# A change to a kernel

A Trainium2 kernel in Tile for eight cores. Each change is traced through the code before it is run; then its result is given, and at the end why.

## The inputs

From the reference program:

~~~python
D_MODEL = 2048
BATCH = 1
SEQ = 256
DEPTH = 1
N_META = 16
HEAD_DIM = 64
RWKV_HEADS = 16
RWKV_WIDTH = RWKV_HEADS * HEAD_DIM
FOX_HEADS = 16
FOX_WIDTH = FOX_HEADS * HEAD_DIM
DECAY_LORA = 96
AAA_LORA = 96
GATE_LORA = 256
D_FF = -(-8 * D_MODEL // (3 * 256)) * 256
Q_BLOCK = 128
RMS_EPS = 1e-6
GN_EPS = 64e-5
ATTN_SCALE = HEAD_DIM ** -0.5
RWKV_SPLITS = (RWKV_WIDTH, 2 * RWKV_WIDTH, 3 * RWKV_WIDTH,
               3 * RWKV_WIDTH + DECAY_LORA, 3 * RWKV_WIDTH + DECAY_LORA + AAA_LORA)
RWKV_COLS = 3 * RWKV_WIDTH + DECAY_LORA + AAA_LORA + GATE_LORA
FOX_SPLITS = (FOX_WIDTH, 2 * FOX_WIDTH, 3 * FOX_WIDTH)
FOX_COLS = 3 * FOX_WIDTH + FOX_HEADS
N_IN = RWKV_COLS + FOX_COLS + 2 * D_MODEL
kernel_name = 'hybrid_rwkv7_fox_meta_gated_block'
F32 = jnp.float32
_drawn_inputs = setup_float32
def setup_float32(seed: int = 0) -> dict:
    key = jax.random.key(0)
    ks = jax.random.split(key, 24)
    nrm = lambda k, shape, scale: jax.random.normal(k, shape, F32) * scale
    Dp = DEPTH
    return {
        'x': nrm(ks[0], (BATCH, SEQ, D_MODEL), 1.0),
        'meta_tokens': nrm(ks[1], (N_META, D_MODEL), 1.0),
        'norm1_g': 1.0 + nrm(ks[2], (Dp, D_MODEL), 0.05),
        'w_in': nrm(ks[3], (Dp, D_MODEL, N_IN), D_MODEL ** -0.5),
        'rwkv_mu': jax.random.uniform(ks[4], (Dp, RWKV_COLS), F32, 0.0, 1.0),
        'rwkv_w0': jax.random.uniform(ks[5], (Dp, RWKV_WIDTH), F32, -5.0, -1.0),
        'rwkv_w2': nrm(ks[6], (Dp, DECAY_LORA, RWKV_WIDTH), 0.5 * DECAY_LORA ** -0.5),
        'rwkv_a0': nrm(ks[7], (Dp, RWKV_WIDTH), 0.1),
        'rwkv_a2': nrm(ks[8], (Dp, AAA_LORA, RWKV_WIDTH), 0.5 * AAA_LORA ** -0.5),
        'rwkv_g2': nrm(ks[9], (Dp, GATE_LORA, RWKV_WIDTH), GATE_LORA ** -0.5),
        'rwkv_k_k': 0.85 + nrm(ks[10], (Dp, RWKV_WIDTH), 0.05),
        'rwkv_k_a': 1.0 + nrm(ks[11], (Dp, RWKV_WIDTH), 0.05),
        'rwkv_r_k': nrm(ks[12], (Dp, RWKV_HEADS, HEAD_DIM), 0.1),
        'rwkv_gn_w': 1.0 + nrm(ks[13], (Dp, RWKV_WIDTH), 0.05),
        'rwkv_gn_b': nrm(ks[14], (Dp, RWKV_WIDTH), 0.01),
        'fox_q_norm_g': 1.0 + nrm(ks[15], (Dp, HEAD_DIM), 0.05),
        'fox_k_norm_g': 1.0 + nrm(ks[16], (Dp, HEAD_DIM), 0.05),
        'fox_f_bias': jax.random.uniform(ks[17], (Dp, FOX_HEADS), F32, 1.0, 4.0),
        'w_branch_a': nrm(ks[18], (Dp, RWKV_WIDTH, D_MODEL), RWKV_WIDTH ** -0.5),
        'w_branch_b': nrm(ks[19], (Dp, FOX_WIDTH, D_MODEL), FOX_WIDTH ** -0.5),
        'w_o': nrm(ks[20], (Dp, D_MODEL, D_MODEL), D_MODEL ** -0.5),
        'norm2_g': 1.0 + nrm(ks[21], (Dp, D_MODEL), 0.05),
        'w_gate_up': nrm(ks[22], (Dp, D_MODEL, 2 * D_FF), D_MODEL ** -0.5),
        'w_down': nrm(ks[23], (Dp, D_FF, D_MODEL), D_FF ** -0.5),
    }
def setup_float32(seed=0):
    import zlib
    import numpy as np
    out = dict(_drawn_inputs(seed))
    spreads = {}
    factors = {'rwkv_w2': 6.449,
     'rwkv_a0': 4.238,
     'rwkv_k_k': 21.54,
     'rwkv_k_a': 3.464,
     'rwkv_gn_w': 3.502,
     'rwkv_gn_b': 28.693,
     'fox_q_norm_g': 7.979,
     'fox_k_norm_g': 5.95}
    for name, (base, spread) in spreads.items():
        noise = np.random.default_rng([zlib.crc32(name.encode()), seed]).standard_normal(out[name].shape)
        drawn = base * np.exp(spread * noise) if base else spread * noise
        out[name] = __import__('jax').numpy.asarray(drawn.astype(out[name].dtype))
    for name, factor in factors.items():
        out[name] = (out[name] * factor).astype(out[name].dtype)
    return out
def setup_inputs():
    return {k: jnp.asarray(v).astype(jnp.bfloat16) for k, v in setup_float32(0).items()}
~~~

## The kernel

This version passes the check below. Parts that the changes do not touch are left out, as marked.

~~~python
import ml_dtypes
import numpy as np
import concourse.bass as bass
from concourse import mybir
BF = mybir.dt.bfloat16
HF = mybir.dt.float16
F32 = mybir.dt.float32
ACT = mybir.ActivationFunctionType
ALU = mybir.AluOpType
AX = mybir.AxisListType
GROUPS = [list(range(8))]
ALL = ("core_a", "core_b", "hbm")
D = 2048
L = 272
KD = 16
DFF = 5632
FH = 704
C_R, C_K, C_V, C_LORA = 0, 1024, 2048, 3072
C_FQ, C_FK, C_FV, C_F, C_G = 3520, 4544, 5568, 6592, 6608
EXPC = float(np.exp(-0.5)) * 0.5
SEG = [(0, 16, 0), (16, 128, 17), (144, 128, 146)]
def input_shard_spec():
    return {
        "rwkv_w0": (None, ALL), "rwkv_w2": (None, None, ALL), "rwkv_a0": (None, ALL),
        "rwkv_a2": (None, None, ALL), "rwkv_g2": (None, None, ALL), "rwkv_k_k": (None, ALL),
        "rwkv_k_a": (None, ALL), "rwkv_r_k": (None, ALL, None), "rwkv_gn_w": (None, ALL),
        "rwkv_gn_b": (None, ALL), "w_branch_a": (None, None, ALL), "w_branch_b": (None, None, ALL),
        "w_o": (None, None, ALL), "norm2_g": (None, ALL), "w_down": (None, None, ALL),
        "x": (None, ALL, None),
    }
# ... lines 31 to 45 left out
def kernel(tc, ins, outs):
# ... lines 47 to 57 left out
    with ExitStack() as es:
# ... lines 59 to 64 left out
        def T(name, shape, dt=BF):
            return sb.tile(shape, dt, name=name)
        TP = T
        def PZ(shape=(128, 272), dt=F32):
            return psz.tile(list(shape), dt, name="z")
        def PW(shape=(128, 512), dt=F32):
            return psw.tile(list(shape), dt, name="w")
        def PM(shape=(128, 512), dt=F32):
            return psm.tile(list(shape), dt, name="m")
        def PT(shape=(128, 512), dt=F32):
            return pst.tile(list(shape), dt, name="t")
        mm = nc.tensor.matmul
        V, A, G = nc.vector, nc.scalar, nc.gpsimd
        LNEXP, TANH = "natural_log_exp_and_others", "exp_and_others"
# ... lines 79 to 81 left out
        def nosync(i, before):
            tc.add_manual_dep(i.ins, before.ins.name, mybir.DependencyInfo(
                mybir.DependencyClass.NoSync, mybir.DependencyReason.DATA), reason="table order")
        def rsqrt(out, in_, scale=1.0, eps=None, behind=None):
            n = in_.shape[0]
            if eps is None:
                ln = A.activation(out, in_, ACT.Ln, scale=scale)
            else:
                ln = A.activation(out, in_, ACT.Ln, scale=scale, bias=epst[0:n, eps:eps + 1])
            if behind is not None:
                nosync(ln, behind)
            return A.activation(out, out, ACT.Exp, scale=-0.5)
        e2 = tc.sbuf_pool(name="e2", bufs=1)
        e2_ = e2.__enter__()
        def T2(name, shape, dt=BF):
            return e2_.tile(shape, dt, name=name)
# ... lines 98 to 102 left out
        def T(name, shape, dt=BF):
            return wp_.tile(shape, dt, name=name)
        def after(dma, trig):
            tc.add_manual_dep(dma.ins, trig.ins.name, mybir.DependencyInfo(
                mybir.DependencyClass.Sync, mybir.DependencyReason.SCHED_ONLY), reason="send first")
# ... lines 108 to 110 left out
        def warm(n):
            p = PM((128, 256))
            for i in range(n):
                mm(p[:], ident, cb[:, 0:256], start=True, stop=True)
# ... lines 115 to 124 left out
        def wload(name, c0, n, k0=0, k1=KD):
            t = wt[name]
            d = nc.sync.dma_start(out=t[:, k0:k1, :], in_=win[0, :, bass.ds(c0, n)].rearrange("(k p) m -> p k m", p=128)[:, k0:k1, :])
            return t, d
# ... lines 129 to 140 left out
        def vload(j, n):
            t, r = (vecB, j - 3) if j < 7 else (vec, j - 7)
            nc.sync.dma_start(out=t[r:r + 1, :], in_=ins[n][0:1, :])
        vload(3, "rwkv_w0")
# ... lines 145 to 172 left out
        def gather(out, in_, pattern="R p f -> S p R f"):
            s = next(sems)
            inc = cc.remote_dma_broadcast_einops(out, in_, remote_sem=s, repeat=pattern)
            t = cc.last_trigger
            cc.wait_inc(s, inc, acquire=[out])
            return t
# ... lines 179 to 221 left out
        for i in range(8):
            o_ = xT[:, 2 * i:2 * i + 2, 16:272].rearrange("p k (r t) -> p k r t", r=8)
            i_ = xA[:].rearrange("p r (k t) -> p k r t", t=32)[:, 2 * i:2 * i + 2, :, :]
            if i in (2, 5):
                A.activation(o_, i_, ACT.Copy)
            else:
                V.tensor_copy(o_, i_)
        w_k, d = wload("w_k", pid * 128 + C_K, 128, 4, KD)
# ... lines 230 to 237 left out
        def proj(w, c0, m, t0=0, t1=L):
            p = PZ((m, t1 - t0))
            for k in range(KD):
                mm(p[:], w[:, k, c0:c0 + m], xT[:, k, t0:t1], start=(k == 0), stop=(k == KD - 1))
            return p
        def shifted(name, w, c0, m, j, out=None, p=None, dve=False):
            p = (proj(w, c0, m) if p is None else p)[0:m, :]
            t = T(name, [m, L], F32)
            if dve:
                V.tensor_scalar(t[:], p[:], om[0:m, j:j + 1], None, ALU.mult)
            else:
                A.activation(t[:], p[:], ACT.Copy, scale=om[0:m, j:j + 1])
            o_ = t if out is None else out
            fin_i = V.scalar_tensor_tensor(o_[:, 1:L], p[:, 0:L - 1], svA[0:m, j:j + 1], t[:, 1:L], ALU.mult, ALU.add)
            if out is not None:
# ... lines 253 to 300 left out
        def S(j, p0=0, p1=128):
            return sv[p0:p1, j:j + 1]
# ... lines 303 to 354 left out
        A.activation(zr[:], pr[:], ACT.Copy, scale=om[:, 0:1])
        def E3(e, off):
            return e[:, 17:275].rearrange("p (c t) -> p c t", c=2)[:, :, off:off + 128]
        def X3(x, p=slice(0, 128)):
            return x[p, 16:272].rearrange("p (c t) -> p c t", c=2)
# ... lines 360 to 363 left out
        def ab(c):
            c0, c1 = 144 * c, 144 + 128 * c
            V.scalar_tensor_tensor(kb[:, c0:c1], ag[:, c0:c1], S(5), rn[:, c0:c1], ALU.mult, ALU.mult)
            V.tensor_tensor(arc[:, c, 0, :], zE[:, c, :], rn[:, c1 - 128:c1], ALU.mult)
            return V.tensor_tensor(bt[:, c1 - 128:c1], kb[:, c1 - 128:c1], E3(Em, 1)[:, c, :], ALU.mult)
        def rc(c):
            z0, c1 = 144 * c or 1, 144 + 128 * c
            V.scalar_tensor_tensor(zr[:, z0:c1], pr[:, z0 - 1:c1 - 1], svA[:, 0:1], zr[:, z0:c1], ALU.mult, ALU.add)
            V.tensor_tensor(arc[:, c, 1, :], zr[:, c1 - 128:c1], E3(Ep, 1)[:, c, :], ALU.mult)
# ... lines 373 to 391 left out
        def filler():
            def piece(w, c0, t0=0, t1=L):
                p = PZ((128, t1 - t0))
                for k in range(KD):
                    mm(p[:], w[:, k, c0:c0 + 128], xT[:, k, t0:t1], start=(k == 0), stop=(k == KD - 1))
                    yield p
            def squares(p):
                n = p.shape[1]
                s = wk.tile([128, L], BF, name="fsq")
                A.activation(s[:, 0:n], p[:], ACT.Square)
                c = wk.tile([128, L], F32, name="fpc")
                V.tensor_copy(c[:, 0:n], p[:])
                return s[:, 0:n], c
            def rstd(s):
                n = s.shape[1]
                pm = PZ((128, n))
                mm(pm[:], bdm, s, start=True, stop=True)
                r = wk.tile([128, L], F32, name="frs")
                marks["ln"] = rsqrt(r[:, 0:n], pm[:], 1.0, 0, pre6)
                return r
# ... lines 412 to 463 left out
            def gate(i, b=None):
                w = (w_ga, w_gb)[i // 2]
                ts = slice(0, 256) if b is None else slice(128 * b, 128 * b + 128)
                for p in piece(w, 128 * (i % 2), 16 + ts.start, 16 + ts.stop):
                    yield
                if "tanh" in marks:
                    tc.keep_in_program_order(A.activation(th[:, i, ts], p[:], ACT.Tanh, scale=0.5))
                else:
                    (V.tensor_copy if i % 2 else A.copy)(gz[:, i, ts], p[:])
                    marks["gz"].append((i, ts))
            pe = {}
            def scores(h, b):
                nk = 144 + 128 * b
                p = (PM if b else PT)((128, L))
                mm(p[:, 0:nk], qT[:, 128 * b:128 * b + 128], kpd[:, h, 0:nk], start=True, stop=False)
                mm(p[:, 0:nk], selt[:, h, :], chl[:, 0:nk], start=False, stop=False)
                mm(p[:, nk - 128:nk], ident, neg, start=False, stop=True)
                nmx, sm = T(f"nmx{h}{b}", [128, 1], F32), T(f"sm{h}{b}", [128, 1], F32)
                V.tensor_reduce(nmx[:], p[:, 0:nk], AX.X, ALU.max, negate=True)
                pe[h, b] = T(f"pe{h}{b}", [128, L])
                A.activation(pe[h, b][:, 0:nk], p[:, 0:nk], ACT.Exp, bias=nmx[:], accum_out=sm[:])
                V.reciprocal(sm[:], sm[:])
                V.tensor_scalar(pe[h, b][:, 0:nk], pe[h, b][:, 0:nk], sm[:], None, ALU.mult)
            def mix(h):
                PTc0, PTc1, PTm = T(f"PTc0{h}", [128, 256]), T(f"PTc1{h}", [128, 128]), T(f"PTm{h}", [16, 256])
                pT = (PM if h else PT)((128, 640), BF)
                for b in range(2):
                    pn_ = pe[h, b]
# ... lines 492 to 495 left out
                if h:
                    A.activation(PTc0[:], pT[:, 0:256], ACT.Copy)
                    A.activation(PTc1[:], pT[:, 256:384], ACT.Copy)
                    A.activation(PTm[:], pT[0:16, 384:640], ACT.Copy)
                else:
                    V.tensor_copy(PTc0[:], pT[:, 0:256])
                    V.tensor_copy(PTc1[:], pT[:, 256:384])
                    V.tensor_copy(PTm[:], pT[0:16, 384:640])
                return PTc0, PTc1, PTm
            def apply(po, h, PTc0, PTc1, PTm):
                ph = slice(64 * h, 64 * h + 64)
                mm(po[ph, :], fvt[1][:, ph], PTc0[:], start=True, stop=False)
                mm(po[ph, 128:256], fvt[2][:, ph], PTc1[:], start=False, stop=False)
                mm(po[ph, :], fvt[0][:, ph], PTm[:], start=False, stop=True)
            def some(g, n):
                for _ in range(n):
                    if next(g, 1) == 1:
                        return
                    yield
# ... lines 515 to 544 left out
        def F(n):
            for _ in range(n):
                u = next(fill_, None)
                if isinstance(u, str):
                    return u
        def late_vectors():
            pv = PT((128, 7), BF)
            nc.tensor.transpose(pv[:], vec[:], ident[0:7, 0:7])
            A.activation(sv[:, 7:14], pv[:], ACT.Copy)
            nosync(V.tensor_copy(sv[64:128, 12:14], sv[0:64, 12:14]), marks["late"])
            V.tensor_scalar(gq[:], S(12), 0.125, None, ALU.mult)
# ... lines 556 to 558 left out
        def bcm(m):
            return m.rearrange("p (a f) -> p a f", a=1).to_broadcast([128, 2, 128])
        def half(c):
            H = (0, 1)
            def HT(n, shape=(128, 2, 128), dt=HF):
                return T(f"{n}_{c}", list(shape), dt)
# ... lines 565 to 568 left out
            if c:
                for h in H:
# ... lines 571 to 573 left out
                    mm(pH[h][:, 2, :], arc[ph, c, 0, :], bt[ph, sl], start=True, stop=True)
            else:
                for i, (lhs, rhs) in enumerate(((bt[:, sl], arc[:, c, 0, :]), (arc[:, c, 0, :], bt[:, sl]))):
                    for h in H:
# ... lines 578 to 610 left out
            def km(h):
                pK = PW((128, 2, 128))
                ph = slice(64 * h, 64 * h + 64)
                mm(pK[:].rearrange("p a t -> p (a t)"), kt[ph, sl], arc[ph, c, :, :].rearrange("p a t -> p (a t)"),
                   start=True, stop=True)
                V.tensor_tensor(KMs[c][:, h, :, :], pK[:], cb[:, 9 * 128:11 * 128].rearrange("p (m t) -> p m t", m=2), ALU.mult)
# ... lines 617 to 624 left out
            def xstep(name, lhs, rhs, dt=HF, add=True):
                px = PW((128, 2, 128))
                for h in H:
                    mm(px[:, h, :], lhs[:, h, :], rhs[:, h, :], start=True, stop=True)
                o = HT(name, dt=dt)
                if add:
                    V.tensor_tensor(o[:], px[:], rhs[:], ALU.add)
                else:
                    V.tensor_copy(o[:], px[:])
                return o
            X2T = xstep("X2T", AA2[:, 0], X1T)
            km(1)
            RHS = HT("RHS", dt=BF)
            def tok_v():
                pt = PT((128, 2, 128), BF)
                nc.tensor.transpose(pt[:, 0, :], zvb[:, sl], ident)
                nc.tensor.transpose(pt[:, 1, :], arc[:, c, 0, :], ident)
                vt[c + 1] = T(f"vt{c + 1}", [128, 128])
                A.activation(vt[c + 1][:], pt[:, 0, :], ACT.Copy)
                A.activation(RHS[:, :, 0:64], pt[:, 1, :].rearrange("p (h d) -> p h d", h=2), ACT.Copy)
            def tok_k():
                pt = PT((128, 2, 128), BF)
                nc.tensor.transpose(pt[:, 0, :], bt[:, sl], ident)
                nc.tensor.transpose(pt[:, 1, :], kt[:, sl], ident)
                bk = T(f"bk{c}", [128, 2, 128])
                A.activation(bk[:], pt[:], ACT.Copy)
                btk[c + 1], ktk[c + 1] = bk[:, 0, :], bk[:, 1, :]
# ... lines 652 to 673 left out
            MM = HT("MM", (128, 2, 2, 128))
            A.activation(MM[:], p[:], ACT.Copy)
            R = xstep("R0", X4T, RHS, BF, False)
# ... lines 677 to 685 left out
            R = xstep("R1", MM[:, 1], R, BF)
# ... lines 687 to 694 left out
            R = xstep("R2", M2[:, 1], R, BF)
# ... lines 696 to 699 left out
        def meta():
            H = (0, 1)
            yield
            A1T, A1, XT = [T("m" + n, [16, 2, 16], HF) for n in ("A1T", "A1", "X1T")]
            AKT, RHS = T("mAKT", [16, 2, 16]), T("mRHS", [16, 2, 64])
            def b16(m):
                return m[0:16, 0:16].rearrange("p (a f) -> p a f", a=1).to_broadcast([16, 2, 16])
            for h in H:
                p = (PT if h else PM)((16, 3, 16))
                ph = slice(64 * h, 64 * h + 64)
                mm(p[:, 0, :], btm[ph, :], arm[ph, :], start=True, stop=True)
                mm(p[:, 1, :], arm[ph, :], btm[ph, :], start=True, stop=True)
                mm(p[:, 2, :], ktm[ph, :], arm[ph, :], start=True, stop=True)
                V.tensor_tensor(A1T[:, h, :], p[:, 0, :], up_s[0:16, 0:16], ALU.mult)
                V.tensor_tensor(A1[:, h, :], p[:, 1, :], lo_d[0:16, 0:16], ALU.mult)
                V.tensor_tensor(AKT[:, h, :], p[:, 2, :], up_s[0:16, 0:16], ALU.mult)
            V.tensor_tensor(XT[:], A1T[:], b16(idh[:]), ALU.add)
            yield
            m3 = T("m3", [16, 3, 128])
            pt = PT((16, 3, 128), BF)
            for i, src in enumerate((zvb, btm, ktm)):
                nc.tensor.transpose(pt[:, i, :], src[:, 0:16], ident)
            A.activation(m3[:], pt[:], ACT.Copy)
            vt[0], btk[0], ktk[0] = m3[:, 0, :], m3[:, 1, :], m3[:, 2, :]
            a, aT = A1, A1T
            for lev in range(4):
                p = PM((16, 3, 2, 16))
                if lev:
                    for h in H:
                        mm(p[:, 2, h, :], a[:, h, :], XT[:, h, :], start=True, stop=True)
                if lev < 3:
                    for h in H:
                        mm(p[:, 0, h, :], aT[:, h, :], a[:, h, :], start=True, stop=True)
                        mm(p[:, 1, h, :], a[:, h, :], aT[:, h, :], start=True, stop=True)
                    n = T(f"mAA{lev}", [16, 2, 2, 16], HF)
                    V.tensor_copy(n[:], p[:, 0:2])
                    a, aT = n[:, 0], n[:, 1]
                if lev:
                    n = T(f"mX{lev}", [16, 2, 16], HF)
                    V.tensor_tensor(n[:], p[:, 2], XT[:], ALU.add)
                    XT = n
                if lev == 2:
                    pR = PW((16, 2, 64))
                    for h in H:
                        mm(pR[:, h, :], AKT[:, h, :], vt[0][:, 64 * h:64 * h + 64], start=True, stop=True)
                    A.activation(RHS[:], pR[:], ACT.Copy)
                yield
            p = PM((16, 2, 64))
            for h in H:
                mm(p[:, h, :], XT[:, h, :], RHS[:, h, :], start=True, stop=True)
            A.activation(Rm[:], p[:], ACT.Copy)
            yield
        def terms():
            rk = T("rk", [128, 256])
            G.tensor_tensor(rk[:], zr[:, 16:], kf[:, 16:], ALU.mult)
            G.tensor_scalar(rk[:], rk[:], S(9), None, ALU.mult)
            pgs = T("pgs", [128, 256], F32)
            bon = T("bon", [128, 256], F32)
            pgw = T("pgw", [128, 256], F32)
            out_terms.extend([bon, pgw])
            yield
            for i in range(2):
                tc.keep_in_program_order(A.activation(tg[64 * i:64 * i + 64, :, :], loA[:, 3 + i:7:2, 16:], ACT.Exp, scale=-1.0))
                yield
            A.activation(tg, tg, ACT.Ln, bias=1.0)
            yield
            tgb = T("tgb", [128, 2, 256])
            A.activation(tgb[:], tg, ACT.Exp, scale=-1.0)
            yield
            pg = PT((128, 256))
            for i in range(2):
                mm(pg[:], g2[:, i, :], tgb[:, i, :], start=(i == 0), stop=(i == 1))
            A.activation(pgs[:], pg[:], ACT.Copy)
            yield
            pb = PW((128, 256))
            mm(pb[:], bd1, rk[:], start=True, stop=True)
            A.activation(bon[:], pb[:], ACT.Copy)
            G.tensor_tensor(bon[:], bon[:], zvb[:, 16:], ALU.mult)
            G.tensor_scalar(bon[:], bon[:], S(8), None, ALU.add)
            G.tensor_tensor(bon[:], bon[:], pgs[:], ALU.mult)
            G.tensor_scalar(pgw[:], pgs[:], S(7), None, ALU.mult)
        out_terms = []
        gens = [half(0), half(1), meta(), terms()]
        next(gens[0])
        F(4)
        next(gens[0])
        F(12)
        late_vectors()
        next(gens[1])
        F(4)
        next(gens[2])
        next(gens[3])
        fills = [4, 4, 0, 0]
        while gens:
            keep = []
            for g, n in zip(gens, fills):
                if next(g, 1) is None:
                    F(n)
                    keep.append((g, n))
            gens, fills = [k[0] for k in keep], [k[1] for k in keep]
        bon, pgw = out_terms
        s_ = next(sems)
        inc = cc.remote_dma_broadcast_einops(xoc[:], xr[:], remote_sem=s_, rearrange="R P S F -> S P R F")
        nosync(cc.triggers[-1], marks["late"])
        cc.wait_inc(s_, inc, acquire=[xoc[:]])
        PH = [slice(0, 64), slice(64, 128)]
        esc = T("esc", [128, 2], F32)
        nosync(V.tensor_tensor(esc[:, 0:1], Ep[:, 16:17], Em[:, 17:18], ALU.mult), marks["late"])
        nosync(V.tensor_tensor(esc[:, 1:2], Ep[:, 145:146], Em[:, 146:147], ALU.mult), marks["late"])
        id2 = TP("id2", [32, 32])
        V.tensor_scalar(id2[:], ident[0:32, 0:32], 2.0, None, ALU.mult)
        S0 = [T("S00", [128, 64]), T("S01", [128, 64])]
        ya = TP("ya", [128, 256])
        GT = T("GT", [128, 64])
        Q = T("Q", [128, 2, 128])
        def qmix(c):
            pQ = PW((128, 128))
            for h, ph in enumerate(PH):
                mm(pQ[ph, :], R3[c][:, h, 0:64], RBTs[c][:, h, :], start=True, stop=True)
            V.tensor_tensor(Q[:, c, :], pQ[:], arc[:, c, 1, :], ALU.add)
        def outs_(c):
            cs = slice(128 * c, 128 * c + 128)
            pY = PW((128, 128))
            for h, ph in enumerate(PH):
                mm(pY[ph, :], R3[c][:, h, 64:128], RBTs[c][:, h, :], start=True, stop=False)
                mm(pY[ph, :], vt[c + 1][:, ph], KMs[c][:, h, 1, :], start=False, stop=False)
            yield
            for h, ph in enumerate(PH):
                mm(pY[ph, :], S0[c][ph, :], Q[ph, c, :], start=False, stop=True)
            yb = T(f"yb{c}", [128, 128])
            V.tensor_copy(yb[:], pY[:])
            yield
            pc = PW((128, 128))
            mm(pc[:], cen, yb[:], start=True, stop=True)
            sqy = T(f"sqy{c}", [128, 128])
            A.activation(sqy[:], pc[:], ACT.Square)
            cpg = T(f"cpg{c}", [128, 128], F32)
            V.tensor_tensor(cpg[:], pc[:], pgw[:, cs], ALU.mult)
            yield
            pvv = PW((128, 128))
            mm(pvv[:], bdm, sqy[:], start=True, stop=True)
            rgn = T(f"rgn{c}", [128, 128], F32)
            marks["rgn"] = rsqrt(rgn[:], pvv[:], 1.0, 1)
            V.tensor_tensor(cpg[:], cpg[:], rgn[:], ALU.mult)
            marks["ya"] = V.tensor_tensor(ya[:, cs], cpg[:], bon[:, cs], ALU.add)
            yield
        pG = PW((128, 64))
        for h, ph in enumerate(PH):
            mm(pG[ph, :], R3[0][:, h, 0:64], btk[1][:, ph], start=True, stop=True)
        for h, ph in enumerate(PH):
            V.tensor_tensor(GT[ph, :], pG[ph, :], ident[ph, ph], ALU.add)
        pS = PW((128, 64))
        for h, ph in enumerate(PH):
            mm(pS[ph, :], btk[0][:, ph], Rm[:, h, :], start=True, stop=False)
            mm(pS[ph, :], ktk[0][:, ph], vt[0][:, ph], start=False, stop=True)
        V.tensor_scalar(S0[0][:], pS[:], esc[:, 0:1], None, ALU.mult)
        qmix(0)
        qmix(1)
        y0, y1 = outs_(0), outs_(1)
        next(y0)
        F(4)
        pS1 = PW((128, 64))
        for h, ph in enumerate(PH):
            mm(pS1[ph, :], btk[1][:, ph], R3[0][:, h, 64:128], start=True, stop=False)
            mm(pS1[ph, :], ktk[1][:, ph], vt[1][:, ph], start=False, stop=False)
            mm(pS1[ph, :], GT[ph, :], S0[0][ph, :], start=False, stop=True)
        V.tensor_scalar(S0[1][:], pS1[:], esc[:, 1:2], None, ALU.mult)
        next(y0)
        next(y1)
        F(4)
        next(y1)
        next(y0)
        F(4)
        next(y1)
        next(y0)
        F(4)
        next(y1)
        rgn_i, ya_i = marks["rgn"], marks["ya"]
        gather(yaA[:], ya[:])
        while "fox" not in marks:
            F(1)
        yb_i = marks["yb"]
        gather(ybA[:], ybt[:])
        pre = tc.keep_in_program_order(A.preload_act_table_set(TANH))
        nosync(pre, rgn_i)
        nosync(pre, marks["ln"])
        marks["tanh"] = True
        for i, ts in marks["gz"]:
            tc.keep_in_program_order(A.activation(th[:, i, ts], gz[:, i, ts], ACT.Tanh, scale=0.5))
        while F(1) != "g3":
            pass
        wp.__exit__(None, None, None)
        e2.__exit__(None, None, None)
        lp = es.enter_context(tc.sbuf_pool(name="late", bufs=1, reuse_waits="tile"))
        def TL(name, shape, dt=BF):
            return lp.tile(shape, dt, name=name)
        T = TL
        wg = [TL(f"wg{i}", [128, 4, 640]) for i in range(4)]
        wgu6 = TL("wgu6", [128, KD, 128])
        hdA = [TL(f"hdA{i}", [128, 8, 256]) for i in range(5)] + [TL("hdA5", [128, 8, 256])]
        fin0 = TL("fin0", [128, 8, 256])
        wu = [TL(f"wu{i}", [128, 4, 640]) for i in range(4)]
        wd = TL("wd", [128, 5, 8, 256])
        wd6 = TL("wd6", [128, 4, 256])
        fin = [fin0, TL("fin1", [128, 8, 256])]
        gu = ins["w_gate_up"][0].rearrange("(k p) m -> p k m", p=128)
        dn = ins["w_down"][0].rearrange("(r q) m -> q r m", q=FH)
        late = []
        for w, off in ((wg, 0), (wu, DFF)):
            for i in range(4):
                for a, b in ([(0, 4)] if off == 0 or i < 3 else [(0, 2), (2, 4)]):
                    late.append((w[i][:, a:b], gu[:, 4 * i + a:4 * i + b, bass.ds(pid * FH + off, 640)]))
        late.append((wgu6[:, :, 0:64], gu[:, :, bass.ds(pid * FH + 640, 64)]))
        late.append((wgu6[:, :, 64:128], gu[:, :, bass.ds(pid * FH + DFF + 640, 64)]))
        for i in range(5):
            late.append((wd[:, i, :, :], dn[128 * i:128 * i + 128]))
        for i in range(2):
            late.append((wd6[64 * i:64 * i + 64], dn[640:704, i::2, :]))
        late = iter(late)
        hist = []
        def flow(n, trig=None):
            for _ in range(n):
                o_, i_ = next(late)
                d = nc.sync.dma_start(out=o_, in_=i_)
                if trig is not None:
                    after(d, trig)
                    trig = None
                if len(hist) >= 2:
                    after(d, hist[-2])
                hist.append(d)
        flow(5)
        flow(2, yb_i)
        mg, h2n = [[T(f"{n}{b}", [128, 2, 128]) for b in range(2)] for n in ("mg", "h2n")]
        h2 = T("h2", [128, 2, 256], F32)
        sq2 = T("sq2", [128, 2, 256])
        TB = [slice(0, 128), slice(128, 256)]
        tt_ = {}
        def branch(i, b):
            w, y = ((wa, yaA), (wb, ybA))[i // 2]
            p = PW((128, 2, 128))
            for m in range(2):
                for k in range(8):
                    mm(p[:, m, :], w[:, k, 128 * m:128 * m + 128], y[:, k, TB[b]], start=(k == 0), stop=(k == 7))
            tt_[i, b] = T(f"t{i}{b}", [128, 2, 128], F32)
            V.scalar_tensor_tensor(tt_[i, b][:], th[:, i:i + 2, TB[b]], 1.0, p[:], ALU.add, ALU.mult)
        def merge(b):
            mg_i = V.tensor_tensor(mg[b][:], tt_[0, b][:], tt_[2, b][:], ALU.add)
            if b:
                flow(1, mg_i)
            gather(mgA[b], mg[b][:].rearrange("p m t -> p (m t)"))
        es.enter_context(tc.manual_schedule(engines={mybir.EngineType.DVE}))
        g2h = T("g2h", [128, 2], F32)
        V.tensor_scalar(g2h[:], sv[:, 10:12], 0.5, None, ALU.mult)
        idf = T("idf", [128, 128], F32)
        V.tensor_copy(idf[:], ident)
        branch(0, 0)
        branch(0, 1)
        branch(2, 0)
        merge(0)
        F(100)
        branch(2, 1)
        merge(1)
        po = []
        for b in range(2):
            p = PW((128, 2, 128))
            po.append(p)
            for m in range(2):
                for r in range(4):
                    mm(p[:, m, 32 * r:32 * r + 32], xoc[:, 4 * b + r, 128 * m:128 * m + 128], id2[:], start=(m == 0 and r == 0), stop=False)
        warm(3)
        for b, ts in enumerate(TB):
            p = po[b]
            g_ = mgA[b].rearrange("p r (m t) -> p r m t", m=2)
            for m in range(2):
                for k in range(KD):
                    mm(p[:, m, :], wo[:, k, 128 * m:128 * m + 128], g_[:, k // 2, k % 2, :], start=False, stop=(m == 1 and k == KD - 1))
            h2_i = V.tensor_tensor(h2n[b][:], p[:], g2h[:].rearrange("p (m o) -> p m o", o=1).to_broadcast([128, 2, 128]), ALU.mult)
            if b == 0:
                flow(1, h2_i)
            gather(h2A[:, b], h2n[b][:].rearrange("p m t -> p (m t)"))
            A.activation(sq2[:, :, ts], p[:], ACT.Square, scale=0.5)
            A.activation(h2[:, :, ts], p[:], ACT.Copy, scale=0.5)
        pss = PT((1, 256))
        pht = PM((128, 2, 256))
        def sumsq(b):
            for m in range(2):
                mm(pss[:, TB[b]], ones[:, 0:1], sq2[:, m, TB[b]], start=(m == 0), stop=(m == 1))
        def residual(b):
            for m in range(2):
                nc.tensor.transpose(pht[:, b, 128 * m:128 * m + 128], h2[:, m, TB[b]], idf[:])
        flow(9, h2_i)
        h2t = T("h2t", [128, 2, 256], F32)
        residual(0)
        sumsq(0)
        hb = h2A[:].rearrange("p b r (m t) -> p r m b t", m=2)
        def ffn_mm(p, w, c0, b):
            for k in range(KD):
                wk_ = w[k // 4][:, k % 4, c0:c0 + 128] if w is not wgu6 else w[:, k, c0:c0 + 128]
                o_, i_ = (p[:].rearrange("p (b t) -> p b t", b=2), hb[:, k // 2, k % 2]) if b is None else (p[:, TB[b]], hb[:, k // 2, k % 2, b])
                mm(o_, wk_, i_, start=(k == 0), stop=(k == KD - 1))
        def act_hidden(hd, pgt, pup, m, u0):
            g = wk.tile([128, 256], F32, name="gg")
            u = wk.tile([128, 256], F32, name="uu")
            t = wk.tile([128, 256], F32, name="tt")
            V.tensor_tensor(g[0:m, :], pgt, rst2[0:m, :], ALU.mult)
            A.activation(t[0:m, :], g[0:m, :], ACT.Tanh, scale=0.5)
            V.tensor_tensor(u[0:m, :], pup, rst2[u0:u0 + m, :], ALU.mult)
            V.scalar_tensor_tensor(t[0:m, :], t[0:m, :], 1.0, g[0:m, :], ALU.add, ALU.mult)
            V.tensor_tensor(hd, t[0:m, :], u[0:m, :], ALU.mult)
        hd = [T(f"hd{i}", [128 if i < 5 else 64, 256]) for i in range(6)]
        first = [(PZ((128, 256)), PW((128, 256))) for i in range(2)]
        for j in range(2):
            for i in range(2):
                ffn_mm(first[i][0], wg, 128 * i, j)
                ffn_mm(first[i][1], wu, 128 * i, j)
                if j == 0 and i == 0:
                    sumsq(1)
                    ssl = T("ssl", [1, 256], F32)
                    A.activation(ssl[:], pss[:], ACT.Copy)
                    gather(ssA[:], ssl[:], "R p f -> S (R p) f")
                if j == 1 and i == 0:
                    prs = PT((128, 256))
                    sshi, sslo = T("sshi", [8, 256]), T("sslo", [8, 256])
                    V.tensor_copy(sshi[:], ssA[:])
                    V.tensor_tensor(sslo[:], ssA[:], sshi[:], ALU.subtract)
                    mm(prs[:], ones[0:8, :], sshi[:], start=True, stop=False)
                    mm(prs[:], ones[0:8, :], sslo[:], start=False, stop=True)
                    rst2 = T("rst2", [128, 256], F32)
                    tc.keep_in_program_order(A.preload_act_table_set(LNEXP))
                    rsqrt(rst2[:], prs[:], 1.0 / D, 0)
                    tc.keep_in_program_order(A.preload_act_table_set(TANH))
        residual(1)
        A.activation(h2t[:], pht[:], ACT.Copy)
        col.__exit__(None, None, None)
        cc = es.enter_context(tc.collective(replica_groups=GROUPS, shared_outs=[t[:] for t in hdA[0:5] + fin] + [hdA[5][0:64]], sems=10))
        sems = iter(cc.sems)
        ORD = (0, 1, 2, 3, 5, 4)
        for i in ORD:
            if i < 2:
                pgt, pup = first[i]
            elif i < 5:
                pgt, pup = PZ((128, 256)), PW((128, 256))
                for w, p in ((wg, pgt), (wu, pup)):
                    ffn_mm(p, w, 128 * i, None)
            else:
                p = PZ((128, 256))
                ffn_mm(p, wgu6, 0, None)
            if i < 5:
                act_hidden(hd[i][:], pgt[:], pup[:], 128, 0)
            else:
                act_hidden(hd[i][:], p[0:64, :], p[64:128, :], 64, 64)
            gather(hdA[i][:] if i < 5 else hdA[i][0:64], hd[i][:])
            if i == 5:
                nc.sync.dma_start(out=hdA[5][64:128, 0:8:2, :], in_=hdA[5][0:64, 1:8:2, :])
        def down(b, c0, c1):
            po = PW((128, c1 - c0))
            for i in ORD:
                for r in range(8 if i < 5 else 4):
                    w, h = (wd[:, i, r, c0:c1], hdA[i][:, r]) if i < 5 else (wd6[:, r, c0:c1], hdA[i][:, 2 * r])
                    mm(po[:], h[:, TB[b]], w, start=(i == 0 and r == 0), stop=(i == 4 and r == 7))
            ob = T(f"ob{b}{c0}", [128, c1 - c0])
            V.scalar_tensor_tensor(ob[:], po[:], 0.5, h2t[:, b, c0:c1], ALU.mult, ALU.add)
            gather(fin[b][:, :, c0:c1], ob[:])
        for b, cuts in enumerate(((0, 256), (0, 128, 192, 256))):
            for c0, c1 in zip(cuts[:-1], cuts[1:]):
                down(b, c0, c1)
            nc.scalar.dma_start(out=outs[0][0, 128 * b:128 * b + 128, :].rearrange("p (r c) -> p r c", r=8), in_=fin[b][:])
~~~

## The check

Each version is built for the chip and then run in the instruction-level simulator with its race detector on. The run must end, and the outputs must be finite and agree with the reference within bounds. A version can fail by a data race, a semaphore race, a deadlock, NaN or inf, wrong values, a read of memory that it has not written, or a refusal by the build. The simulator fills memory that was never written with NaN and refuses most reads of bytes that still belong to an earlier tile. Tile gives a tile its slot at its first write; tiles of one tag take their slots in the order in which the code first writes them, while other ready work may be reordered; a deadlock over slots is found when the kernel is built.

## Change 1, to the kernel above

~~~diff
--- before.py
+++ after.py
@@ -907,7 +907,7 @@
         late = []
         for w, off in ((wg, 0), (wu, DFF)):
             for i in range(4):
-                for a, b in ([(0, 4)] if off == 0 or i < 3 else [(0, 2), (2, 4)]):
+                for a, b in ([(0, 4)] if off == 0 or i == 1 else [(0, 2), (2, 4)]):
                     late.append((w[i][:, a:b], gu[:, 4 * i + a:4 * i + b, bass.ds(pid * FH + off, 640)]))
         late.append((wgu6[:, :, 0:64], gu[:, :, bass.ds(pid * FH + 640, 64)]))
         late.append((wgu6[:, :, 64:128], gu[:, :, bass.ds(pid * FH + DFF + 640, 64)]))
@@ -944,8 +944,7 @@
             V.scalar_tensor_tensor(tt_[i, b][:], th[:, i:i + 2, TB[b]], 1.0, p[:], ALU.add, ALU.mult)
         def merge(b):
             mg_i = V.tensor_tensor(mg[b][:], tt_[0, b][:], tt_[2, b][:], ALU.add)
-            if b:
-                flow(1, mg_i)
+            flow(1, mg_i)
             gather(mgA[b], mg[b][:].rearrange("p m t -> p (m t)"))
         es.enter_context(tc.manual_schedule(engines={mybir.EngineType.DVE}))
         g2h = T("g2h", [128, 2], F32)
~~~

### Trace

1. The diff, hunk by hunk.
 - Hunk 1 alters the condition that splits the `wu` loads. Previously only `i == 3` was split into `(0, 2), (2, 4)`; now every `wu` piece except `i == 1` is. It touches the `late` list and the slices `wu[i][:, a:b]` and `gu`.
 - Hunk 2 makes `flow(1, mg_i)` unconditional in `merge`, so that it also runs for `b == 0`. It touches the sync DMA queue, `hist`, and one more Sync edge from a DVE add.

2. Shapes of the new pieces. For `i = 0`, the pieces are `wu[0][:, 0:2]` from `gu[:, 0:2, ...]` and `wu[0][:, 2:4]` from `gu[:, 2:4, ...]`. For `i = 2` they use `gu[:, 8:10]` and `gu[:, 10:12]`. Both sides are [128, 2, 640], and together they cover all four k-rows once. The pieces are disjoint, so they need no order between themselves.

3. Does the earlier `flow(1, mg_i)` close a cycle? `after(d, trig)` makes a sync DMA wait for the add in `merge(0)`. That add needs `tt_[0, 0]` and `tt_[2, 0]`, which come from `branch(0, 0)` and `branch(2, 0)`. These read `wa`, `wb`, `yaA`, `ybA` and `th`. None of them is a tile of the `late` list, so nothing ahead of the add waits on the held DMA. The edge to `hist[-2]` points backwards to an earlier DMA. No cycle appears in the printed lines.

4. The list length before the change, as a baseline. `wg` gives 4, `wu` gives 1+1+1+2 = 5, `wgu6` gives 2, `wd` gives 5 and `wd6` gives 2: 18 in all. The takes were `flow(5)`, `flow(2, yb_i)`, one in `merge(1)`, one at `h2_i` with `b == 0`, and `flow(9, h2_i)`: 5+2+1+1+9 = 18. Every entry was issued.

5. The list length after the change. `wg` gives 4, and `wu` gives 2+1+2+2 = 7. With 2+5+2 more, the total is 20, at indices 0 to 19. The takes are 5+2+1+1+1+9 = 19. Two entries were added and one take was added.

6. The trips by hand.
 - `flow(5)` issues 0 to 4: `wg` 0 to 3 and `wu[0][:, 0:2]`.
 - `flow(2, yb_i)` issues 5 and 6: `wu[0][:, 2:4]` and `wu[1]`.
 - `merge(0)` issues 7, `wu[2][:, 0:2]`; `merge(1)` issues 8, `wu[2][:, 2:4]`.
 - The `h2_i` call issues 9, `wu[3][:, 0:2]`.
 - `flow(9, h2_i)` issues 10 to 18: `wu[3][:, 2:4]`, the two `wgu6` halves, `wd` 0 to 4, and `wd6[0:64]`.
 - Index 19, `late.append((wd6[64 * i:64 * i + 64], ...))` with `i = 1`, is never taken.

7. Does anything else take the last entry or write `wd6[64:128]`? `late = iter(late)` is advanced only by `next(late)` in `flow`. All lines from the `late` pool to the end are printed, and no further `flow` call follows `flow(9, h2_i)`. The only other uses of `wd6` are its allocation, `TL("wd6", [128, 4, 256])`, and the read. Partitions 64 to 127 of `wd6` therefore have no writer.

8. Is that half read? In `down`, `ORD` reaches `i = 5` with `range(4)`, and the operands are `wd6[:, r, c0:c1]` and `hdA[i][:, 2 * r]`. Both span all 128 partitions. For the first call, `down(0, 0, 256)`, the matmul for `r = 0` reads `wd6[0:128, 0, 0:256]`. Partitions 64 to 127 of the partner are real data: the sync copy into `hdA[5][64:128, 0:8:2, :]` fills the even slots used here. The contraction does include the unwritten half. The Trainium skill's TensorE page gives the product as `lhsT.T @ rhs` over those partitions, so nothing masks it.

9. What lies in those bytes? `wd6` comes from the pool `late`, opened after `wp` and `e2` were closed. The bytes are either never written or left over from an earlier tile. The simulator refuses the latter and holds NaN in the former.

10. Weighing. The new DMA pieces and the earlier trigger hold up. The missing final load is independent of scheduling: 20 entries against 19 takes leaves the upper half of `wd6` unwritten, and the first `i = 5` matmul of `down` reads it. The forecast is a failure by a read of memory that was not written under that tile.

Verdict before the run: it reads memory that it has not written, or goes out of bounds (chance of passing: 3 in 100).

### Result

The version read memory that it had not written, or went out of bounds.

~~~text
concourse.bass_interp.WorkerFailure: Worker process crashed during simulation: 1 (exit code 1), 2 (exit code 1), 3 (exit code 1), 4 (exit code 1), 8 (exit code 1)
Worker 1 raised RuntimeError: Attempt to read data for sbuf tensor wd6_1160 (id: 215) accessed memory that's potentially conflicting with
- KM1_446 (line 104, id: 93)
- RB0_447 (line 104, id: 94)
~~~

## Trying a fix

Steps 5 to 8 found this fault: 20 entries in `late` meet 19 takes, so `wd6[64:128]` has no writer. The message's `wd6_1160` is that tile, refused at its read. `KM1_446` and `RB0_447` are, by their names, earlier tiles whose bytes still lie in the unwritten half.

~~~diff
--- before.py
+++ after.py
@@ -987,5 +987,5 @@
             for m in range(2):
                 nc.tensor.transpose(pht[:, b, 128 * m:128 * m + 128], h2[:, m, TB[b]], idf[:])
-        flow(9, h2_i)
+        flow(10, h2_i)
         h2t = T("h2t", [128, 2, 256], F32)
         residual(0)
~~~

The takes become 5+2+1+1+1+10 = 20, equal to the entries, so `next(late)` neither runs dry nor leaves one behind, and index 19 writes `wd6[64:128]` before `down` reads it. The load adds no tile and no space. Its edge to `hist[-2]` points backwards. What remains is a second fault hidden by the first, such as an order problem of the earlier `flow(1, mg_i)` in `merge(0)`; step 3 found none, so the risk is small. Chance of passing: 91 in 100.

The patched version passed the check.

The run confirms that 20 takes for 20 entries suffice, with both of the change's hunks in place; it is a simulator result, not run on a chip. The patch cures the fault and gives up nothing of the change: it adds only the missing load, with the `hist[-2]` edge that every later load has. The try reads `KM1_446` and `RB0_447` as earlier tiles by their names, since the calls that name them are in left-out lines. The message says more: its `line 104` is the printed `return wp_.tile(shape, dt, name=name)`, so both are tiles of the pool closed by `wp.__exit__` before the pool `late` was opened.

## Why change 1 failed

The deciding rule is the checker's: most reads of bytes that still belong to an earlier tile are refused, this matmul's read of `wd6` among them. Before the change, 18 takes met 18 entries, so each byte of `wd6` was written before `down` read it. A chip would be harmed too (not run): by the Trainium skill's TensorE page the product is `lhsT.T @ rhs`, so stale bytes would multiply the real rows in `hdA[5][64:128, 0:8:2, :]` and give wrong sums.

The trace in hindsight. The forecast was right, by the real cause. Steps 5 to 8 decided it, and they hold. Step 9 left open whether the bytes were never written or left over; the message settles that they conflict with other tiles. Step 3's finding that the extra trigger makes no cycle agrees with the build having reached simulation, and with the patched version passing with that trigger kept. The count rested on no left-out line.

To carry over. When a change alters how many entries a work list holds, or how many calls draw from it, recount entries against takes and find who reads the buffer of each entry that is left over.
